# A change to a kernel

A Trainium2 kernel in raw Bass. Each change is traced through the code before it is run; then its result is given, and at the end why.

## The inputs

From the reference program:

~~~python
D_MODEL = 1024
BATCH = 1
SEQ = 256
DEPTH = 2
CHUNK = 64
CONV_K = 4
EPS = 1e-6
H_A = 4
DK_A = 128
DV_A = 128
H_B = 4
DK_B = 64
DV_B = 128
H_C = 4
DK_C = 64
DV_C = 128
GLA_RANK = 16
GLA_TAU = 16.0
QK_A = H_A * DK_A
V_A = H_A * DV_A
QK_B = H_B * DK_B
V_B = H_B * DV_B
QK_C = H_C * DK_C
V_C = H_C * DV_C
N_BRANCH = 3
BRANCH_WIDTH = V_A
IN_SPLITS = (QK_A, QK_A, V_A, V_A, H_A, H_A,
             QK_B, QK_B, V_B, V_B, H_B, H_B,
             QK_C, QK_C, V_C, V_C, GLA_RANK)
IN_WIDTH = sum(IN_SPLITS)
D_FF = 2816
N_EXPERTS = 8
TOP_K = 2
D_FF_EXPERT = 3584
N_DENSE = (DEPTH + 1) // 2
N_MOE = DEPTH // 2
kernel_name = "hybrid_deltanet_mlstm_gla_moe_adaln"
~~~

The reference program's inputs, by name, type and shape:

~~~text
x: float32 [1, 256, 1024]
c: float32 [1, 1024]
w_ada: float32 [2, 1024, 6144]
b_ada: float32 [2, 6144]
g_mix: float32 [2, 1024]
g_ffn: float32 [2, 1024]
g_final: float32 [1024]
w_in: float32 [2, 1024, 5152]
conv_a: float32 [2, 4, 1536]
a_log: float32 [2, 4]
dt_bias: float32 [2, 4]
norm_a: float32 [2, 128]
conv_b: float32 [2, 4, 512]
b_i: float32 [2, 4]
b_f: float32 [2, 4]
norm_b: float32 [2, 128]
w_gla2: float32 [2, 16, 256]
b_gla: float32 [2, 256]
norm_c: float32 [2, 128]
w_br: float32 [2, 3, 512, 1024]
w_mg: float32 [2, 3, 1024, 1024]
b_mg: float32 [2, 3, 1024]
w_o: float32 [2, 1024, 1024]
w1_d: float32 [1, 1024, 2816]
w3_d: float32 [1, 1024, 2816]
w2_d: float32 [1, 2816, 1024]
w_router: float32 [1, 1024, 8]
b_router: float32 [1, 8]
w1_e: float32 [1, 8, 1024, 3584]
w3_e: float32 [1, 8, 1024, 3584]
w2_e: float32 [1, 8, 3584, 1024]
~~~

## The kernel

This version passes the check below. Parts that the changes do not touch are left out, as marked.

~~~python
from contextlib import ExitStack
import numpy as np
import concourse.bass as bass
from concourse import mybir
F32 = mybir.dt.float32
F32R = mybir.dt.float32r
I32 = mybir.dt.int32
U32 = mybir.dt.uint32
ACT = mybir.ActivationFunctionType
ALU = mybir.AluOpType
X = mybir.AxisListType.X
P = 128
D = 1024
KD = D // P
SEQ = 256
NT = SEQ // P
# ... lines 17 to 19 left out
DEPTH = 2
# ... lines 21 to 60 left out
def mod_group(s, l, piece, hf):
    s.group([("ada", l, k, piece * D + hf * W512) for k in range(2)], [("mod", l, piece, hf)])
def schedule():
    s = Schedule()
    for l in range(DEPTH):
# ... lines 66 to 71 left out
        for name, col, i in (("qkvA", QA, 0), ("qkvA", QA + 512, 2), ("qkvA", QA + 1024, 4), ("qkB", QB, 0),
# ... lines 73 to 76 left out
            if col == QA:
                s.add(("cum", l), ("la", l))
# ... lines 79 to 117 left out
        for hf in range(2):
# ... lines 119 to 136 left out
def place_jobs(jobs):
    uses, where, sums_at = [0] * ALL_BANKS, {}, None
    for i, key in enumerate(jobs):
        ffn = key[0] == "ffn"
        if ffn and sums_at is None:
# ... lines 142 to 149 left out
def low_makers(slabs):
    made, out = {"low_pool": 0, "low_dve": 0}, []
    for (kind, *where), _, _ in slabs:
        who = "low_pool"
        if kind == "ada":
            l, k, col = where
            piece = col // D
# ... lines 157 to 203 left out
def hybrid_kernel(nc, x, c, w_ada, b_ada, g_mix, g_ffn, g_final, w_in, conv_a, a_log, dt_bias, norm_a,
                  conv_b, b_i, b_f, norm_b, w_gla2, b_gla, norm_c, w_br, w_mg, b_mg, w_o,
                  w1_d, w3_d, w2_d, w_router, b_router, w1_e, w3_e, w2_e, out):
    with ExitStack() as ctx:
        sems = {}
        def S(name):
            if name not in sems:
                sems[name] = ctx.enter_context(nc.semaphore(name))
            return sems[name]
# ... lines 213 to 217 left out
        xs = sb("xs", [P, NT, D])
        mod = sb("mod", [P, 2, D])
# ... lines 220 to 243 left out
        st = sb("st", [P, 64])
# ... lines 245 to 278 left out
        LB = wk(NT * 512, NT, 512)
# ... lines 280 to 299 left out
        grow = LB.rearrange("p t n -> p (t n)")
        bmg = XB.rearrange("p t n -> p (t n)")
        oss = st[:, 16:40]
        osq = [UU.rearrange("p t n -> p (t n)"), wT.rearrange("p t n -> p (t n)"), AT.rearrange("p t n -> p (t n)")]
        sq = [XB[:, 0, :], XB[:, 1, :]]
        h = work[:, 0:NT * D].rearrange("p (t d) -> p t d", t=NT)
        mg_s = [wT[:, 0, :], wT[:, 1, :]]
        gates = {2: flat(vb_at, D), 5: flat(qg_at, D)}
        merged = work[:, 12 * SEQ:12 * SEQ + NT * D].rearrange("p (t d) -> p t d", t=NT)
# ... lines 309 to 316 left out
        h_words = NT * D
        extra = work[:, h_words:h_words + (MRING - RING) * 2048].rearrange("p (s k n) -> p s k n", s=MRING - RING, k=4)
        assert h_words + (MRING - RING) * 2048 <= a2_at
        facc = flat(dm_at, NT * D).rearrange("p (t d) -> p t d", t=NT)
        y = XB.rearrange("p t n -> p (t n)")
        xgT = hT[:].rearrange("p s k i -> p s (k i)")[:, :, 0:D].rearrange("p s (k i) -> p s k i", i=P)
        m1 = mod[:, 1, :]
# ... lines 324 to 333 left out
        def at(where, t=None, n=4):
            k, a = where
            return scal[:, k, :, a:a + n] if t is None else scal[:, k, t, a:a + n]
# ... lines 337 to 350 left out
        before = sb("before", [P, P])
# ... lines 352 to 372 left out
        def _(sp):
# ... lines 374 to 393 left out
            for n, (key, (kt, width), _) in enumerate(plan.slabs):
                if n == RING:
                    sp.dma_start(xs[:], x[0].rearrange("(t p) d -> p t d", p=P)).then_inc(S("x_landed"), 16)
# ... lines 397 to 400 left out
            def experts(blk):
                with sp.Fori(0, N_EXP) as e:
                    m = [0]
                    def mslab(w, r0, c0):
# ... lines 405 to 409 left out
                        if i == RING:
                            sp.wait_ge(S("h_ready"), 2 * DEPTH * NT)
# ... lines 412 to 427 left out
            for t in range(NT):
                sp.wait_ge(S("y_ready"), t + 1)
                sp.dma_start(out[0, t * P:(t + 1) * P, :], xs[:, t, :]).then_inc(S("out_stored"), 16)
            sp.wait_ge(S("out_stored"), 16 * NT)
        @block.gpsimd
        def _(pool):
            k = [0]
            def chain(ins):
                k[0] += 1
                ins.then_inc(S("pool_chain"), 1)
                pool.wait_ge(S("pool_chain"), k[0])
# ... lines 439 to 451 left out
            chain(pool.memset(st[:], 0.0))
# ... lines 453 to 466 left out
            chain(pool.tensor_scalar(negI[:], tri[:], -1.0, -NEG, ALU.add, ALU.mult))
            chain(pool.tensor_scalar(negS[:], negS[:], -1.0, -NEG, ALU.add, ALU.mult))
            chain(pool.tensor_scalar(negL[:], negL[:], -1.0, -NEG, ALU.add, ALU.mult))
# ... lines 470 to 502 left out
            pool.wait_ge(S("h_ready"), 2 * DEPTH * NT)
# ... lines 504 to 520 left out
        def _(pe):
# ... lines 522 to 547 left out
            def group(keys, nslab, targets, pre=None):
# ... lines 549 to 553 left out
                if pre is not None:
# ... lines 555 to 574 left out
            def token_group(keys, x, nslab=2, wd=W512, pre=None):
                group(keys, nslab, [(t, slice(0, wd), by_tokens(x, t, wd), pre is None) for t in range(NT)], pre)
# ... lines 577 to 581 left out
            def mod_products(l, piece, hf):
                def operands(k0, w, kk, xp, wp):
                    return cact[:, xp, k0 + kk:k0 + kk + 1].broadcast_to([P, P]), w[:, wp, kk, :]
                group([("mod", l, piece, hf)], 2, [(0, slice(0, W512), operands, True)])
# ... lines 586 to 594 left out
            for l in range(DEPTH):
# ... lines 596 to 604 left out
                def make_hT(which):
                    for t in range(NT):
                        pe.wait_ge(S("h_ready"), (2 * l + which) * NT + t + 1)
                        for q in range(2):
                            transposes(("hT", l, which, t, q), lambda i: h[:, t, (4 * q + i) * P:(4 * q + i + 1) * P])
                    pe.wait_ge(S("hT_ready"), (2 * l + which + 1) * 4)
# ... lines 611 to 627 left out
                def small_products():
# ... lines 629 to 635 left out
                    o = begin(("la", l))
# ... lines 637 to 651 left out
                def row_matrix(key, where, mask, t):
                    o = begin(key)
                    if mask is not None:
                        for hh in range(H):
                            mm(o[:, hh * P:(hh + 1) * P], ident[:], mask[:], hh == 0, False)
                    for hh in range(H):
                        ins = mm(o[:, hh * P:(hh + 1) * P],
                                 scal[:, where[0], t, where[1] + hh:where[1] + hh + 1].broadcast_to([P, P]),
                                 ident[:], mask is None and hh == 0, hh == H - 1)
# ... lines 661 to 926 left out
                            for q in range(2):
                                gather(mbegin(e, MJOB[("xg", q)]), range(4 * q, 4 * q + 4))
                        if f > 0:
                            mdown(f - 1)
                pe.wait_ge(S("pwT_ready"), blk * (N_EXP + 1) + N_EXP + 1)
                scatter(N_EXP, 0)
            pe.sem_inc(S("edown_done"), 2 * NF)
            pe.sem_inc(S("mslab_mid"), 2 * NF)
            expert_block(0)
            pe.wait_ge(S("route_ready"), 1)
            with pe.If(pe.value_load(over[0:1, 0:1], min_val=0, max_val=1) > 0):
                expert_block(1)
        @block.scalar
        def _(act):
            k = [0]
            def chain(ins):
                k[0] += 1
                ins.then_inc(S("act_chain"), 1)
                act.wait_ge(S("act_chain"), k[0])
            hi = [0]
            def slabs_ahead(count):
                while hi[0] < min(count, len(plan.slabs)):
                    n = hi[0]
                    hi[0] += 1
                    kt, width = plan.slabs[n][1]
                    act.wait_ge(S(f"slab{n % RING}"), 16 * (n // RING + 1))
                    if n >= SPLITS:
                        act.wait_ge(S(plan.slabs[n - SPLITS][2][0]), plan.slabs[n - SPLITS][2][1])
                    act.activation(wsplit[:, n % SPLITS, 0, 0:kt, 0:width], ring[:, n % RING, 0:kt, 0:width],
                                   ACT.Copy).then_inc(S("high_ready"), 1)
            def ahead(key):
                slabs_ahead(plan.need[key] + 2)
            def job(key):
                ahead(key)
                act.wait_ge(S("mm_done"), JOB[key] + 1)
                return banks[WHERE[key][0]]
            def free(key, ins):
                ins.then_inc(S(f"bank_free{WHERE[key][0]}"), 1)
            def done(name, ins, n=1):
                ins.then_inc(S(name), n)
# ... lines 967 to 981 stand in the diff
            slabs_ahead(2)
            def small_loads(l):
                def small(dst, src):
                    load("small_landed", dst, src)
                small(grow, g_mix[l:l + 1, :].broadcast_to([P, D]))
                for s in range(2):
                    small(mod[:, s, :], b_ada[l:l + 1, s * D:(s + 1) * D].broadcast_to([P, D]))
                small(convr[:, 0:1536], conv_a[l])
                small(convr[:, 1536:2048], conv_b[l])
                small(bglar[:], b_gla[l].rearrange("(k p) -> k p", p=P))
                win = w_in[l].rearrange("(k p) n -> p k n", p=P)
                small(wsm[:, :, 16:24], win[:, :, AB:AB + 8])
                small(wsm[:, :, 24:32], win[:, :, IF:IF + 8])
                small(wsm[:, :, 0:16], win[:, :, GC:GC + 16])
                small(wsm[:, :, 32:40], w_router[0].rearrange("(k p) n -> p k n", p=P))
                small(wgla[:], w_gla2[l])
                small(bias16[:, 0:4], dt_bias[l:l + 1, :].broadcast_to([P, 4]))
                small(bias16[:, 8:12], b_i[l:l + 1, :].broadcast_to([P, 4]))
                small(bias16[:, 12:16], b_f[l:l + 1, :].broadcast_to([P, 4]))
                small(cf16[:, 0:4], a_log[l:l + 1, :].broadcast_to([P, 4]))
                small(normr[:, 0, :], norm_a[l:l + 1, :].broadcast_to([P, P]))
                small(normr[:, 1, :], norm_b[l:l + 1, :].broadcast_to([P, P]))
                small(normr[:, 2, :], norm_c[l:l + 1, :].broadcast_to([P, P]))
                small(brt[:], b_router[0:1, :].broadcast_to([P, 8]))
            act.wait_ge(S("c_turned"), 1)
            chain(act.activation(cactf[:], banks[7][:, 0:8], ACT.Silu))
            done("cact_ready", act.activation(cact[:, 0, :], cactf[:], ACT.Copy))
            act.wait_ge(S("consts_ready"), 1)
            small_loads(0)
            for l in range(DEPTH):
                if l == 0:
                    act.wait_ge(S("x_landed"), 16)
# ... lines 1014 to 1023 stand in the diff
                done("wsm_high", act.activation(wsm2[:, 0], wsm[:], ACT.Copy))
                def copy_hT(which):
                    for t in range(NT):
                        for q in range(2):
                            b = job(("hT", l, which, t, q))
                            done("hT_high", act.activation(hT[:, 0, 4 * q:4 * q + 4, t * P:(t + 1) * P], h4(b[:]),
                                                           ACT.Copy))
                copy_hT(0)
                act.wait_ge(S("h_ready"), (2 * l + 1) * NT)
                for s in range(2):
                    load("ffn_rows_landed", mod[:, s, :],
                         b_ada[l:l + 1, (3 + s) * D:(4 + s) * D].broadcast_to([P, D]))
                ahead(("small", l))
                act.wait_ge(S("abs_ready"), 2 * l + 1)
                chain(act.activation(sc(EX), sc(AB_), ACT.Exp, scale=-1.0))
# ... lines 1039 to 1044 stand in the diff
                for i in range(6):
                    ahead(("qkvA", l, i))
                    act.wait_ge(S("conv_ready"), l * 16 + 2 * i + 2)
                    done("fA_ready", act.activation(fA[:, 2 * i:2 * i + 2, :], fA[:, 2 * i:2 * i + 2, :], ACT.Silu), 2)
                for i in range(2):
                    ahead(("qkB", l, i))
                    act.wait_ge(S("conv_ready"), l * 16 + 12 + 2 * i + 2)
                    done("fB_ready", act.activation(fB[:, 2 * i:2 * i + 2, :], fB[:, 2 * i:2 * i + 2, :], ACT.Silu), 2)
                for t in range(NT):
                    b = job(("TQ", l, t))
                    if t:
                        act.wait_ge(S("sq_used"), l * 4 + 2 * t - 1)
                    chain(act.activation(sq[0], b[:], ACT.Square))
                    act.sem_inc(S(f"bank_free{WHERE[('TQ', l, t)][0]}"), 1)
                    act.sem_inc(S("sq_ready"), 1)
                    b = job(("TK", l, t))
                    if t:
                        act.wait_ge(S("sq_used"), l * 4 + 2 * t)
                    chain(act.activation(sq[1], b[:], ACT.Square))
                    act.sem_inc(S(f"bank_free{WHERE[('TK', l, t)][0]}"), 1)
                    act.sem_inc(S("sq_ready"), 1)
                ahead(("qkC", l, 0))
                act.wait_ge(S("ss_ready"), l + 1)
                done("lnss_ready", act.activation(ssA[:], ssA[:], ACT.Ln, bias=cst[:, 0:1]))
                for i in range(2):
                    b = job(("qkC", l, i))
                    chain(act.activation(fC[:, 2 * i:2 * i + 2, :].rearrange("p a b -> p (a b)"), b[:], ACT.Copy,
                                         scale=0.125 if i == 0 else 1.0))
                    act.sem_inc(S(f"bank_free{WHERE[('qkC', l, i)][0]}"), 1)
                act.sem_inc(S("fC_ready"), 1)
                ahead(("vB", l, 0))
                act.wait_ge(S("glaexp_in"), l + 1)
                chain(act.activation(tc2, uc, ACT.Exp, scale=-1.0))
                chain(act.activation(uc, uc, ACT.Exp))
                chain(act.activation(tc1, tc1, ACT.Exp))
                chain(act.activation(bc, bc, ACT.Exp))
                act.sem_inc(S("glaexp_ready"), 1)
                for name in ("vB", "vC"):
                    for t in range(NT):
                        b = job((name, l, t))
                        chain(act.activation(vB[:, t, :, 0:128] if name == "vB" else h4(vC[:, t, :]), h4(b[:]), ACT.Copy))
# ... lines 1086 to 1105 left out
                ahead(("mod", l, *LEVEL_MODS[2]))
# ... lines 1107 to 1112 left out
                ahead(("X", l, LEVELS - 1, 0))
# ... lines 1114 to 1129 left out
                        act.sem_inc(S(f"bank_free{WHERE[(name, l, t)][0]}"), 1)
                        act.sem_inc(S("gate_ready"), 1)
                gate("oB", oBg, ACT.Sigmoid)
                job(("OC", l, NT - 1))
                for piece in (2, 5):
                    load("gate_rows_landed", gates[piece], b_ada[l:l + 1, piece * D:(piece + 1) * D].broadcast_to([P, D]))
                for i, (g, o) in enumerate(((0, oA), (2, oC), (1, nB))):
                    act.wait_ge(S("o_ready"), l * 3 + i + 1)
                    done("osq_ready", act.activation(osq[g], o.rearrange("p t n -> p (t n)"), ACT.Square))
                act.wait_ge(S("oss_ready"), l + 1)
                done("orstd_ready", rstd(oss, oss, P))
                gate("zA", zA, ACT.Silu)
                gate("zC", zC, ACT.Silu)
                ahead(("mod", l, 5, 1))
                act.wait_ge(S("y_branch"), l * 6 + 4)
                load("gffn_landed", grow, g_ffn[l:l + 1, :].broadcast_to([P, D]))
                for g in range(3):
                    load("bmg_landed", bmg[32 * g:32 * g + 1, :], b_mg[l, g:g + 1, :])
                def y_high(g):
                    for t in range(NT):
                        b = job(("yT", l, g, t))
                        done("yT_high", act.activation(yT[g][:, 0, :, t * P:(t + 1) * P], h4(b[:]), ACT.Copy))
                y_high(0)
                y_high(1)
                m = 0
                for g in range(3):
                    for hf in range(2):
                        for t in range(NT):
                            key = ("mg", l, g, hf, t)
                            b = job(key)
                            if m >= 2:
                                act.wait_ge(S("merged_ready"), l * 12 + m - 1)
                            chain(act.activation(mg_s[m % 2], b[:], ACT.Sigmoid))
                            act.sem_inc(S(f"bank_free{WHERE[key][0]}"), 1)
                            act.sem_inc(S("mgate_ready"), 1)
                            m += 1
                    if g == 0:
                        y_high(2)
                for t in range(NT):
                    for q in range(2):
                        key = ("mT", l, t, q)
# ... lines 1171 to 1177 stand in the diff
                    def gT_copy(f):
                        for t in range(NT):
                            key = ("ffn", l, "gT", f, t)
                            b = job(key)
                            if f > 0:
                                act.wait_ge(S("down_done"), 2 * f)
                            kt = widths[f] // P
                            done("gT_high", act.activation(fgT[t][:, 0, 0:kt, :],
                                                           b[:, 0:widths[f]].rearrange("p (a b) -> p a b", b=P),
                                                           ACT.Copy))
                    for f in range(len(widths) + 1):
                        if f < len(widths):
                            for t in range(NT):
                                key = ("ffn", l, "w1", f, t)
                                b = job(key)
                                if f > 0:
                                    act.wait_ge(S("g_ready"), (f - 1) * NT + t + 1)
                                done("silu_ready", act.activation(fs[t][:, 0:widths[f]], b[:, 0:widths[f]], ACT.Silu))
                                act.wait_ge(S("silu_ready"), f * NT + t + 1)
                                act.sem_inc(S(f"bank_free{WHERE[key][0]}"), 1)
                        if f > 0:
                            gT_copy(f - 1)
            act.wait_ge(S("route_in"), 1)
            done("route_exp", act.activation(comb[:, :, 0:8], comb[:, :, 0:8], ACT.Exp))
            act.wait_ge(S("h_ready"), 2 * DEPTH * NT)
            load("gfinal_landed", mod[:, 0, :], g_final.rearrange("(o d) -> o d", o=1).broadcast_to([P, D]))
            assert hi[0] == len(plan.slabs)
            def expert_block(blk):
                jb = MOE_BASE + blk * JBLOCK + FIRST
                fb = blk * N_EXP * NF
                def take_y(e):
                    act.wait_ge(S("edown_done"), e * (2 * NF) + (2 * fb + 2 * NF))
                    for hf in range(2):
                        act.activation(y[:, hf * W512:(hf + 1) * W512], facc_ps[hf][:], ACT.Copy) \
                            .then_inc(S("ey_half"), 1)
                    act.wait_ge(S("ey_half"), e * 2 + (blk * (N_EXP + 1) * 2 + 2))
                    act.sem_inc(S("ybank_free"), 1)
                    act.sem_inc(S("ey_ready"), 1)
                act.wait_ge(S("y_zero"), 2 * blk + 2)
                for q in range(FIRST):
# ... lines 1218 to 1233 left out
                            kind, n = moe_free(i - SPLITS)
                            if kind == "mm_done":
                                act.wait_ge(S(kind), e * JPER + (jb + n))
                            else:
                                act.wait_ge(S(kind), e * (2 * NF) + (blk * N_EXP * 2 * NF + 2 * NF + n))
                            act.activation(wsplit[:, (len(plan.slabs) + i) % SPLITS, 0], mslot(i % MRING), ACT.Copy) \
                                .then_inc(S("mhigh_ready"), 1)
                    mhigh(1)
                    take_y(e)
                    for f in range(NF + 1):
                        if f < NF:
                            mhigh(moe_slab("w1", f) + 3)
                            i = MJOB[("w1", f)]
                            b = mjob(i)
                            act.wait_ge(S("eg_ready"), e * NF + (fb + f + 1))
                            act.activation(fs[f % 2], b[:], ACT.Silu).then_inc(S("esilu_ready"), 1)
                            act.wait_ge(S("esilu_ready"), e * NF + (fb + f + 1))
                            mfree(i)
                        if f == 0:
                            i = MJOB[("pwt",)]
                            b = mjob(i)
                            act.activation(pwT, b[:, 0:SEQ], ACT.Copy).then_inc(S("pwT_ready"), 1)
                            act.wait_ge(S("pwT_ready"), e + (blk * (N_EXP + 1) + 2))
                            mfree(i)
                        if f > 0:
                            i = MJOB[("gT", f - 1)]
                            b = mjob(i)
                            act.wait_ge(S("edown_done"), e * (2 * NF) + (2 * fb + 2 * NF + 2 * (f - 3) + 2))
                            act.activation(fgT[(f - 1) % 2][:, 0], h4(b[:]), ACT.Copy).then_inc(S("egT_high"), 1)
                        if f < NF - 1:
                            mhigh(moe_slab("w1", f) + (5 if f else 3) + 2)
                        if f == NF - 1:
                            mhigh(SPER - 3)
                            for q in range(2):
                                b = mjob(MJOB[("xg", q)])
                                act.activation(xgT[:, 0, 4 * q:4 * q + 4, :], h4(b[:]), ACT.Copy) \
                                    .then_inc(S("xg_high"), 1)
                            mhigh(SPER - 1)
                take_y(N_EXP)
            expert_block(0)
# ... lines 1274 to 1280 stand in the diff
            def chain(ins):
                k[0] += 1
                ins.then_inc(S("dve_chain"), 1)
                v.wait_ge(S("dve_chain"), k[0])
            def job(key):
                v.wait_ge(S("mm_done"), JOB[key] + 1)
                return banks[WHERE[key][0]]
            def fr(key):
# ... lines 1289 to 1298 stand in the diff
                    v.sem_inc(S("h_ready"), 1)
            def mod_low(l, piece, hf):
                for n, (key, _, _) in enumerate(plan.slabs):
                    if key[0] == "ada" and (key[1], key[3]) == (l, piece * D + hf * W512) and lows_by[n][0] == "low_dve":
                        w = wsplit[:, n % SPLITS]
                        v.wait_ge(S("high_ready"), n + 1)
                        tt(w[:, 1], ring[:, n % RING], w[:, 0].bitcast(F32), ALU.subtract).then_inc(S("low_dve"), 1)
            def add_mods(l, where):
                groups = [(piece, hf) for piece, _ in where for hf in range(2)]
                mod_low(l, *groups[0])
                for i, (piece, hf) in enumerate(groups):
                    if i + 1 < len(groups):
                        mod_low(l, *groups[i + 1])
                    if i == 0:
                        v.wait_ge(S("small_landed"), SMALLS * (l + 1))
                    add_mod(l, piece, dict(where)[piece], (hf,))
            def add_mod(l, piece, row, halves=(0, 1)):
                for hf in halves:
                    b = job(("mod", l, piece, hf))
                    s = row[:, hf * 512:(hf + 1) * 512]
                    chain(tt(s, b[:], s, ALU.add))
                    fr(("mod", l, piece, hf))
            def low(key, high, n, src, hi_ap, lo_ap, ready):
                v.wait_ge(S(high), n)
                chain(tt(lo_ap, src, hi_ap.bitcast(F32), ALU.subtract))
                fr(key)
                v.sem_inc(S(ready), 1)
            def hT_low(l, which):
                for t in range(NT):
                    for q in range(2):
                        key = ("hT", l, which, t, q)
                        d = hT[:, :, 4 * q:4 * q + 4, t * P:(t + 1) * P]
                        low(key, "hT_high", (2 * l + which) * 4 + 2 * t + q + 1, h4(job(key)[:]), d[:, 0], d[:, 1],
                            "hT_ready")
            v.sem_inc(S("mlow_dve"), low_part(0)[2])
            v.wait_ge(S("cact_ready"), 1)
            tt(cact[:, 1, :], cactf[:], cact[:, 0, :].bitcast(F32), ALU.subtract).then_inc(S("cact_low"), 1)
            v.wait_ge(S("x_landed"), 16)
# ... lines 1337 to 1342 stand in the diff
                fr(("cols", l))
                v.wait_ge(S("wsm_high"), l + 1)
                tt(wsm2[:, 1], wsm[:], wsm2[:, 0].bitcast(F32), ALU.subtract).then_inc(S("wsm_ready"), 1)
                hT_low(l, 0)
                v.wait_ge(S("masks_ready"), 1)
                b = job(("small", l))
                chain(v.tensor_copy(small_T, b[0:32, 0:SEQ]))
                fr(("small", l))
                v.sem_inc(S("small_T_ready"), 1)
                b = job(("turned", l))
                pv = b[:, 0:64].rearrange("p (t n) -> p t n", n=32)
                chain(tt(sc(RAW), pv[:, :, 16:32], rep(bias16[:], NT), ALU.add))
                fr(("turned", l))
                chain(tt(sc(RAW), sc(RAW), rep(sgn16[:], NT)))
                chain(v.scalar_tensor_tensor(sc(AB_), sc(RAW), -1.0, sc(RAW), ALU.mult, ALU.max))
                v.sem_inc(S("abs_ready"), 1)
                v.wait_ge(S("softplus_ln"), 2 * l + 1)
                chain(v.scalar_tensor_tensor(sc(SP), sc(RAW), 0.0, sc(LG), ALU.max, ALU.add))
                v.wait_ge(S("cf_exp"), l + 1)
                chain(tt(sc(SP), sc(SP), rep(cf16[:], NT)))
                v.sem_inc(S("decay_ready"), 1)
                def conv(i):
                    key = ("qkvA", l, i) if i < 6 else ("qkB", l, i - 6)
                    b = job(key)
                    for j in range(2):
                        f = 2 * i + j
                        dst = fA[:, f, :] if i < 6 else fB[:, f - 12, :]
                        src = b[:, j * SEQ:(j + 1) * SEQ]
                        tap = lambda q: cols[:, 4 * f + q:4 * f + q + 1]
                        chain(v.tensor_scalar(dst, src, tap(3), None, ALU.mult))
                        for s in range(1, 4):
                            chain(v.scalar_tensor_tensor(dst[:, s:SEQ], src[:, 0:SEQ - s], tap(3 - s),
                                                         dst[:, s:SEQ], ALU.mult, ALU.add))
                        v.sem_inc(S("conv_ready"), 1)
                    fr(key)
                conv(0)
                conv(1)
                b = job(("cum", l))
                pv = b[:, 0:128].rearrange("p (t i n) -> p t i n", t=NT, i=4)
                chain(v.tensor_copy(sc(CUM), pv[:, :, 0, :]))
                chain(v.tensor_copy(sc(TOT), pv[:, :, 1, :]))
                chain(v.tensor_copy(tot2[:].rearrange("p (t r) n -> p t r n", r=2), pv[:, :, 2:4, :]))
                fr(("cum", l))
                b = job(("la", l))
                for f in range(2):
                    chain(v.tensor_scalar(uc[:, f, :], b[:, f * SEQ:(f + 1) * SEQ], cols[:, 64 + f:65 + f], -1.0,
                                          ALU.add, ALU.mult))
                fr(("la", l))
                chain(v.scalar_tensor_tensor(tc1, uc, -1.0, uc, ALU.mult, ALU.max))
# ... lines 1392 to 1394 left out
                chain(v.tensor_scalar(tc2, tc2, -1.0 / 16.0, None, ALU.mult))
                for f in range(2):
                    chain(v.tensor_tensor_scan(bc[:, f, :], rst[:], tc2[:, f, :], 0.0, ALU.mult, ALU.add))
# ... lines 1398 to 1409 left out
                chain(stt(at(BJ), lk, -0.5, gc, ALU.mult, ALU.subtract))
                chain(stt(at(Z1), lk, -0.5, gc, ALU.mult, ALU.add))
                chain(tt(at(Z1), at(Z1), lb, ALU.add))
                chain(stt(at(Z2), lq, -0.5, gc, ALU.mult, ALU.add))
# ... lines 1414 to 1455 left out
                def stabilise_3():
# ... lines 1457 to 1463 left out
                    chain(v.tensor_scalar(at(NZ), at(MX), -1.0, None, ALU.mult))
                    chain(tt(at(T0), at(MP), at(MX), ALU.subtract))
                    chain(stt(at(T1), at(MX), -1.0, sc(CUM, 12, 4), ALU.mult, ALU.subtract))
# ... lines 1467 to 1482 left out
                for lev in range(1, 6):
# ... lines 1484 to 1491 left out
                    if lev < 5:
# ... lines 1493 to 1495 left out
                        add_mod(l, piece, mod[:, piece - 3, :], (hf,))
# ... lines 1497 to 1551 left out
                for n in range(NCH):
# ... lines 1553 to 1569 left out
                    for p in range(2):
                        chain(stt(SB[:, p, :], SB[:, p, :], spc[:, n, p:p + 1], b[:, p * 129:(p + 1) * 129],
                                  ALU.mult, ALU.add))
# ... lines 1573 to 1577 left out
                    for p in range(2):
                        chain(stt(SC[:, p, :], SC[:, p, :], aeC[:, p, n:n + 1], b[:, p * P:(p + 1) * P],
                                  ALU.mult, ALU.add))
                    fr(("KVC", l, n))
                    b = job(("P3", l, n))
                    for hh in range(H):
                        hs = slice(hh * P, (hh + 1) * P)
                        chain(stt(SA[:, hs], SA[:, hs], geA[:, n, hh:hh + 1], b[:, hs], ALU.mult, ALU.add))
# ... lines 1586 to 1607 left out
                chain(stt(at(T0), dB[:], -1.0, dB[:], ALU.mult, ALU.max))
# ... lines 1609 to 1621 left out
                for g, o in enumerate((oA, nB, oC)):
                    chain(tt(heads(o), heads(o), bc3(oss[:, 8 * g:8 * g + 8], P)))
                for g, (o, z) in enumerate(((oA, zA), (nB, oBg), (oC, zC))):
                    if g != 1:
                        v.wait_ge(S("gate_ready"), l * 3 * NT + (2 if g == 0 else 3) * NT)
                        chain(tt(heads(z), heads(z), rep(normr[:, g, :], NT * H)))
                    for t in range(NT):
                        chain(tt(o[:, t, :], o[:, t, :], z[:, t, :]))
                        v.sem_inc(S("y_branch"), 1)
                v.wait_ge(S("gate_rows_landed"), 32 * (l + 1))
                add_mods(l, ((2, gates[2]), (5, gates[5])))
                def y_low(g):
                    for t in range(NT):
                        key = ("yT", l, g, t)
                        d = yT[g][:, :, :, t * P:(t + 1) * P]
                        low(key, "yT_high", l * 6 + 2 * g + t + 1, h4(job(key)[:]), d[:, 0], d[:, 1], "yT_ready")
                y_low(0)
                y_low(1)
                m = 0
                for g in range(3):
                    for hf in range(2):
                        for t in range(NT):
                            v.wait_ge(S("mgate_ready"), l * 12 + m + 1)
                            b = job(("br", l, g, hf, t))
                            dst = merged[:, t, hf * 512:(hf + 1) * 512]
                            if g == 0:
                                chain(tt(dst, b[:], mg_s[m % 2]))
                            else:
                                chain(tt(mg_s[m % 2], b[:], mg_s[m % 2]))
                                chain(tt(dst, dst, mg_s[m % 2], ALU.add))
                            fr(("br", l, g, hf, t))
                            v.sem_inc(S("merged_ready"), 1)
                            m += 1
                    if g == 0:
                        y_low(2)
                for t in range(NT):
                    for q in range(2):
                        key = ("mT", l, t, q)
                        d = mT[:, :, 4 * q:4 * q + 4, t * P:(t + 1) * P]
                        low(key, "mT_high", l * 4 + 2 * t + q + 1, h4(job(key)[:]), d[:, 0], d[:, 1], "mT_ready")
                def residual(bank_ap, gate, t, hf, tmp):
# ... lines 1663 to 1676 stand in the diff
                    widths = ffn_widths(D_FF)
                    def g_low(f):
                        for t in range(NT):
                            key = ("ffn", l, "gT", f, t)
                            kt = widths[f] // P
                            low(key, "gT_high", f * NT + t + 1,
                                job(key)[:, 0:widths[f]].rearrange("p (a b) -> p a b", b=P), fgT[t][:, 0, 0:kt, :],
                                fgT[t][:, 1, 0:kt, :], "gT_ready")
                    for f, wd in enumerate(widths):
                        if f > 0:
                            g_low(f - 1)
                        for t in range(NT):
                            key = ("ffn", l, "w3", f, t)
                            b = job(key)
                            v.wait_ge(S("silu_ready"), f * NT + t + 1)
                            if f > 0:
                                v.wait_ge(S("gT_ready"), (f - 1) * NT + t + 1)
                            chain(tt(fg[t][:, 0:wd], fs[t][:, 0:wd], b[:, 0:wd]))
                            fr(key)
                            v.sem_inc(S("g_ready"), 1)
                    g_low(len(widths) - 1)
                    v.wait_ge(S("down_done"), 2 * len(widths))
                    for t in range(NT):
                        for hf in range(2):
                            residual(facc_ps[2 * t + hf][:], 5, t, hf, Dm[:, 0, :])
                            v.sem_inc(S(f"bank_free{NBANK + 2 * t + hf}"), 1)
                        v.sem_inc(S("x_ready"), 1)
                else:
                    b = job(("logitsT", l))
                    chain(v.tensor_copy(logits_T, b[0:8, 0:SEQ]))
                    fr(("logitsT", l))
                    v.sem_inc(S("logits_T_ready"), 1)
                    b = job(("router", l))
                    lg = route[:, 0:16].rearrange("p (t n) -> p t n", n=8)
                    lg2 = route[:, 0:16]
                    chain(tt(lg, b[:, 0:16].rearrange("p (t n) -> p t n", n=8), rep(brt[:], NT), ALU.add))
                    fr(("router", l))
                    four = lambda ap: ap.rearrange("p (t a b) -> p t a b", t=NT, b=8)
                    cmp, eq = four(route[:, 64:192]), four(route[:, 192:320])
                    mine = lg2.rearrange("p (t a o) -> p t a o", t=NT, o=1).broadcast_to([P, NT, 8, 8])
                    other = lg2.rearrange("p (t o a) -> p t o a", t=NT, o=1).broadcast_to([P, NT, 8, 8])
# ... lines 1718 to 1725 left out
                    top = st[:, 32:34]
# ... lines 1727 to 1740 left out
            def expert_block(blk):
# ... lines 1742 to 1752 left out
                def make_picks(e):
                    for t in range(NT):
                        v.tensor_scalar(pick[:, t, :], slot_no[blk], rank[:, t, e], sel[:, t, e],
                                        ALU.is_equal, ALU.mult)
                        ins = v.tensor_scalar(pickw[:, t, :], slot_no[blk], rank[:, t, e], comb[:, t, e],
                                              ALU.is_equal, ALU.mult)
# ... lines 1759 to 1780 left out
                with v.Fori(0, N_EXP) as e:
# ... lines 1782 to 1793 left out
                        i = MJOB[("gT", f)]
                        d = fgT[f % 2]
                        v.wait_ge(S("egT_high"), e * NF + (fb + f + 1))
                        v.tensor_tensor(d[:, 1], h4(banks[i % NBANK][:]), d[:, 0].bitcast(F32), ALU.subtract) \
                            .then_inc(S("egT_ready"), 1)
                        v.wait_ge(S("egT_ready"), e * NF + (fb + f + 3))
                        v.sem_inc(S(f"bank_free{i % NBANK}"), 1)
                    for f in range(NF):
                        mlow(moe_slab("w1", f) + 3)
                        if f == 0:
                            add_scattered(e, MJOB[("sc", 0, 0)])
                        else:
                            g_low(f - 1)
                        mlow(moe_slab("w1", f) + 5)
                        i = MJOB[("w3", f)]
                        v.wait_ge(S("mm_done"), e * JPER + (jb + i + 1))
                        v.wait_ge(S("esilu_ready"), e * NF + (fb + f + 1))
                        v.wait_ge(S("egT_ready"), e * NF + (fb + f + 1))
                        v.tensor_tensor(fg[f % 2], fs[f % 2], banks[i % NBANK][:], ALU.mult) \
                            .then_inc(S("eg_ready"), 1)
                        v.wait_ge(S("eg_ready"), e * NF + (fb + f + 3))
                        v.sem_inc(S(f"bank_free{i % NBANK}"), 1)
                        if f == 2:
                            make_picks(bass.ds(e + 1, 1))
                        if f == NF - 1:
                            for q in range(2):
                                v.wait_ge(S("mm_done"), e * JPER + (jb + MJOB[("xg", q)] + 1))
                                xg_low(h4(banks[MJOB[("xg", q)] % NBANK][:]), xgT[:, :, 4 * q:4 * q + 4, :],
                                       e * 2 + (blk * (N_EXP * 2 + FIRST) + FIRST + q + 1), MJOB[("xg", q)])
                        mlow(moe_slab("w1", f) + (5 if f else 3) + 2)
                    g_low(NF - 1)
                    mlow(SPER - 1)
                add_scattered(N_EXP, 0)
            v.sem_inc(S("eg_ready"), 2)
            v.sem_inc(S("egT_ready"), 2)
            expert_block(0)
            with v.If(v.value_load(over[0:1, 0:1], min_val=0, max_val=1) > 0):
                expert_block(1)
            for t in range(NT):
                chain(tt(facc[:, t, :], facc[:, t, :], gates[5]))
                chain(tt(xs[:, t, :], xs[:, t, :], facc[:, t, :], ALU.add))
# ... lines 1835 to 1841 stand in the diff
        "conv_b", "b_i", "b_f", "norm_b", "w_gla2", "b_gla", "norm_c", "w_br", "w_mg", "b_mg", "w_o",
        "w1_d", "w3_d", "w2_d", "w_router", "b_router", "w1_e", "w3_e", "w2_e"]
def kernel(**inputs):
    import numpy as _np
    import concourse.bacc as _bacc
    from concourse import mybir as _mybir
    from concourse.bass_utils import run_bass_kernel_spmd as _run
    nc = _bacc.Bacc("TRN2", target_bir_lowering=False, num_devices=1)
    arrays, args = {}, []
    for name in _INS:
        a = _np.ascontiguousarray(inputs[name])
        arrays[f"in_{name}_dram"] = a
        args.append(nc.dram_tensor(f"in_{name}_dram", a.shape, _mybir.dt.from_np(a.dtype), kind="ExternalInput").ap())
    args.append(nc.dram_tensor("out_0_dram", (1, SEQ, D), F32, kind="ExternalOutput").ap())
    hybrid_kernel(nc, *args)
    r = _run(nc, [arrays], core_ids=[0])
    return r.results[0]["out_0_dram"]
~~~

## The check

Each version is built for the chip and then run in the instruction-level simulator with its race detector on. The run must end, and the outputs must be finite and agree with the reference within bounds. A version can fail by a data race, a semaphore race, a deadlock, NaN or inf, wrong values, a read of memory that it has not written, or a refusal by the build. The simulator fills memory that was never written with NaN and refuses most reads of bytes that still belong to an earlier tile.

## Change 1, to the kernel above

~~~diff
--- before.py
+++ after.py
@@ -967,15 +967,17 @@
             def rstd(dst, src, div):
                 chain(act.activation(dst, src, ACT.Ln, bias=cst[:, 0:1], scale=1.0 / div))
                 return act.activation(dst, dst, ACT.Exp, scale=-0.5)
-            def rms(l, which, ready=lambda t: None):
-                for t in range(NT):
-                    ready(t)
-                    for q in range(2):
-                        chain(act.activation(h[:, t, q * 512:(q + 1) * 512], xs[:, t, q * 512:(q + 1) * 512], ACT.Square,
-                                             accum_out=st[:, 4 * t + q:4 * t + q + 1]))
+            def rms(parts):
+                for t, q, ready in parts:
+                    if ready is not None:
+                        act.wait_ge(S(ready[0]), ready[1])
+                    chain(act.activation(h[:, t, q * 512:(q + 1) * 512], xs[:, t, q * 512:(q + 1) * 512], ACT.Square,
+                                         accum_out=st[:, 4 * t + q:4 * t + q + 1]))
+                for t in range(NT):
                     chain(act.activation(st[:, 4 * t + 2:4 * t + 3], st[:, 4 * t:4 * t + 1], ACT.Identity,
                                          bias=st[:, 4 * t + 1:4 * t + 2]))
-                    done("rstd_ready", rstd(st[:, 4 * t + 3:4 * t + 4], st[:, 4 * t + 2:4 * t + 3], D))
+                both = st[:, 0:4 * NT].rearrange("p (t a) -> p t a", a=4)
+                done("rstd_ready", rstd(both[:, :, 3], both[:, :, 2], D))
             def load(name, dst, src):
                 act.dma_start(dst, src).then_inc(S(name), 16)
             load("c_landed", crow[:], c[0].rearrange("(k p) -> k p", p=P))
@@ -1014,10 +1016,10 @@
                     act.wait_ge(S("cact_ready"), 1)
                 else:
                     slabs_ahead(plan.need[("ffn", l - 1, "gT", len(ffn_widths(D_FF)) - 1, NT - 1)] + 4)
-                    act.wait_ge(S("x_ready"), 2 * NT * l)
+                    act.wait_ge(S("x_ready"), NT * l)
                     small_loads(l)
                 ahead(("mod", l, 0, 1))
-                rms(l, 0)
+                rms([(t, q, None) for t in range(NT) for q in range(2)])
                 act.wait_ge(S("small_landed"), SMALLS * (l + 1))
                 chain(act.activation(cf16[:, 0:4], cf16[:, 0:4], ACT.Exp))
                 done("cf_exp", act.activation(cf16[:, 0:4], cf16[:, 0:4], ACT.Copy, scale=-1.0))
@@ -1039,6 +1041,7 @@
                 done("softplus_ln", act.activation(sc(LG), sc(EX), ACT.Ln, bias=cst[:, 1:2]))
                 act.wait_ge(S("decay_ready"), l + 1)
                 done("beta_ready", act.activation(at(BETA), sc(SP, 4, 4), ACT.Exp))
+                ahead(("la", l))
                 act.wait_ge(S("abs_ready"), 2 * l + 2)
                 chain(act.activation(tc1, tc1, ACT.Exp, scale=-1.0))
                 done("softplus_ln", act.activation(tc1, tc1, ACT.Ln, bias=cst[:, 1:2]))
@@ -1171,7 +1174,7 @@
                         b = job(key)
                         done("mT_high", act.activation(mT[:, 0, 4 * q:4 * q + 4, t * P:(t + 1) * P], h4(b[:]), ACT.Copy))
                 ahead(("wo", l, 1, 1))
-                rms(l, 1, lambda t: act.wait_ge(S("x_ready"), 2 * l * NT + t + 1))
+                rms([(t, hf, ("x_half", (2 * l + hf) * NT + t + 1)) for hf in range(2) for t in range(NT)])
                 copy_hT(1)
                 if l == 0:
                     widths = ffn_widths(D_FF)
@@ -1274,7 +1277,7 @@
             act.wait_ge(S("route_ready"), 1)
             with act.If(act.value_load(over[0:1, 0:1], min_val=0, max_val=1) > 0):
                 expert_block(1)
-            rms(DEPTH, 0, lambda t: act.wait_ge(S("x_ready"), 2 * NT * DEPTH - NT + t + 1))
+            rms([(t, q, ("x_ready", NT * (DEPTH - 1) + t + 1)) for t in range(NT) for q in range(2)])
         @block.vector
         def _(v):
             k = [0]
@@ -1289,10 +1292,11 @@
                 v.sem_inc(S(f"bank_free{WHERE[key][0]}"), 1)
             def tt(o, a, b, op=ALU.mult):
                 return v.tensor_tensor(o, a, b, op)
+            def gain():
+                chain(v.scalar_tensor_tensor(mod[:, 1, :], mod[:, 1, :], 1.0, grow, ALU.add, ALU.mult))
             def normalise(l, which):
-                chain(v.scalar_tensor_tensor(mod[:, 1, :], mod[:, 1, :], 1.0, grow, ALU.add, ALU.mult))
-                for t in range(NT):
-                    v.wait_ge(S("rstd_ready"), (2 * l + which) * NT + t + 1)
+                v.wait_ge(S("rstd_ready"), 2 * l + which + 1)
+                for t in range(NT):
                     chain(v.scalar_tensor_tensor(h[:, t, :], xs[:, t, :], st[:, 4 * t + 3:4 * t + 4], mod[:, 1, :],
                                                  ALU.mult, ALU.mult))
                     chain(tt(h[:, t, :], h[:, t, :], mod[:, 0, :], ALU.add))
@@ -1337,6 +1341,7 @@
             for l in range(DEPTH):
                 v.wait_ge(S("consts_ready"), 1)
                 add_mods(l, ((0, mod[:, 0, :]), (1, mod[:, 1, :])))
+                gain()
                 normalise(l, 0)
                 b = job(("cols", l))
                 chain(v.tensor_copy(cols[:], b[:, 0:66]))
@@ -1663,14 +1668,14 @@
                     cs = slice(hf * 512, (hf + 1) * 512)
                     chain(tt(tmp, bank_ap, gates[gate][:, cs]))
                     chain(tt(xs[:, t, cs], xs[:, t, cs], tmp, ALU.add))
+                v.wait_ge(S("gffn_landed"), 16 * (l + 1))
+                gain()
                 for hf in range(2):
                     for t in range(NT):
                         b = job(("wo", l, hf, t))
                         residual(b[:], 2, t, hf, Dm[:, 0, :])
                         fr(("wo", l, hf, t))
-                        if hf == 1:
-                            v.sem_inc(S("x_ready"), 1)
-                v.wait_ge(S("gffn_landed"), 16 * (l + 1))
+                        v.sem_inc(S("x_half"), 1)
                 normalise(l, 1)
                 hT_low(l, 1)
                 if l == 0:
@@ -1835,7 +1840,7 @@
                 v.sem_inc(S("x_ready"), 1)
             v.wait_ge(S("gfinal_landed"), 16)
             for t in range(NT):
-                v.wait_ge(S("rstd_ready"), 2 * DEPTH * NT + t + 1)
+                v.wait_ge(S("rstd_ready"), 2 * DEPTH + 1)
                 chain(stt(xs[:, t, :], xs[:, t, :], st[:, 4 * t + 3:4 * t + 4], mod[:, 0, :], ALU.mult, ALU.mult))
                 v.sem_inc(S("y_ready"), 1)
 _INS = ["x", "c", "w_ada", "b_ada", "g_mix", "g_ffn", "g_final", "w_in", "conv_a", "a_log", "dt_bias", "norm_a",
~~~

### Trace

1. Hunks in order.
 - ACT `rms`: takes a list of (t, q, ready). It does four Squares into `h` with accumulators in `st` columns 0, 1, 4, 5, two Identity sums into columns 2 and 6, then one `rstd` over the pair. `rstd_ready` rises once per call.
 - ACT layer start: the `x_ready` wait drops from `2 * NT * l` to `NT * l`.
 - ACT after `beta_ready`: adds `ahead(("la", l))`, touching `wsplit`, `high_ready` and slab semaphores.
 - ACT `rms(l, 1)`: waits on new `x_half`, hf outer, t inner.
 - ACT last `rms`: `x_ready` at `NT * (DEPTH - 1) + t + 1`.
 - DVE: `gain()` is split from `normalise`, which waits `rstd_ready` once.
 - DVE layer start: calls `gain()` after `add_mods`.
 - DVE residuals: the `gffn_landed` wait and `gain()` move before them; every residual raises `x_half`, none raises `x_ready`.
 - DVE tail: waits `rstd_ready` at `2 * DEPTH + 1`.

2. `x_ready` counts. Increments left in print are the dense FFN tail, once per t at l = 0 (values 1, 2), and `v.sem_inc(S("x_ready"), 1)` in the closing loop (3, 4). ACT at l = 1 waits `NT * l` = 2, which is the end of the dense FFN; the old value 4 was two from wo plus these two, the same point. The last `rms` waits 2 * 1 + t + 1 = 3 for t = 0 and 4 for t = 1. Both are reached exactly, and each names the matching token tile.

3. `x_half` counts. DVE loops hf then t. At l = 0 the increments give (0,0)=1, (0,1)=2, (1,0)=3, (1,1)=4. ACT's list uses `(2 * l + hf) * NT + t + 1`: 1, 2, 3, 4. At l = 1 it gives 5, 6, 7, 8. Order and value agree. DVE alone increments it, so no foreign increment can meet the wait. The increment follows `chain(tt(xs[:, t, cs], ...))`, and chain waits for completion of the add, so the sequencer increment does not run ahead of the write. The hazard the Trainium skill describes on its PSUM page, a sequencer increment on a nop firing before the engine finishes, is excluded by that wait.

4. Can ACT now read `xs` while DVE writes it? At value 1 ACT squares `xs[:, 0, 0:512]`; DVE meanwhile adds into `xs[:, 1, 0:512]`, then `xs[:, 0, 512:1024]`. The bytes are disjoint, and no half is written again before `rms` finishes: the next xs writes are in the FFN, after `normalise`, which waits for `rstd_ready`.

5. `h` is now written earlier, from the first wo residual. Who still uses `work[:, 0:2048]`? `merged` begins at 12 * 256 = 3072 and is untouched. `mg_s` is `wT`, and the residual temporary is `Dm[:, 0, :]`. PE may still be reading mT for wo hf = 1. The definition of mT stands in left-out lines. The old code likewise wrote `h[:, 0, :]` when (1,0) was done and (1,1) possibly not, but it did wait for both hf 0 jobs and (1,0). An mT lying under `h` would therefore be a new race; nothing printed places it there. A contiguous [2, 8, 256] tile (4096 words) starting below 2048 would also run beyond 3072 into `merged`, the source of its own transposes. That makes the overlap unlikely without excluding it. The branch products that read yT precede `merged`, hence wo, so yT is dead.

6. `st` and the strided rstd. `st[:, 0:8]` viewed as (t a) with a = 4 gives `both[:, :, 3]` = columns 3, 7 and `both[:, :, 2]` = columns 2, 6: [P, 2], step four words, partition dim intact. It is a legal ScalarE operand; Ln takes the scalar bias `cst[:, 0:1]` as before. Columns 0, 1, 4, 5 are written by Squares for both q, each chained; 2 and 6 are chained before Ln; Ln is chained before Exp. Columns 16 up belong to `oss`, outside the view. Ln overwrites columns 3 and 7 while DVE might still read them from the preceding `normalise`? DVE chains those reads before later x_half or x_ready increments, which ACT has awaited in every later rms call.

7. `rstd_ready`. Calls are numbered (0,0)=1, (0,1)=2, (1,0)=3, (1,1)=4, final 5. DVE waits 2l + which + 1 = 1..4, then 2 * 2 + 1 = 5. In the tail DVE overwrites `xs` only after 5, when all four final Squares are complete.

8. `gain()` placement. First use: `add_mods` waits `small_landed`, which covers `grow` and both mod rows, and chains its adds. Second use: piece 4 is added to `mod[:, 1, :]` in the level loop, earlier on DVE and chained. `grow` is covered by `gffn_landed` at 16 * (l + 1). ACT issues that load after `y_branch` reaches l * 6 + 4, which DVE raised before `add_mods(l, ((2, ...)))`, so DVE's earlier wait cannot form a cycle. The residual reads `gates[2]`, not mod. The next load into `grow` is `small_loads(1)`, behind `x_ready` 2. It cannot overtake the gain.

9. Could `ahead(("la", l))` deadlock? It splits up to need + 2 slabs, each waiting for slab n - SPLITS to be released. In the schedule `la` is added right after the QA group, so its need should equal that of qkvA 0 and 1; the loop `ahead(("qkvA", l, i))` asks for the same count a little later. PE's consumption of the QA slabs precedes `la`. DVE's `conv(0)`, `conv(1)` and cum need `softplus_ln` at 2l + 1 and `cf_exp`, both already given, and PE can have `decay_ready`. None of these needs the second `softplus_ln` that ACT issues afterwards. The exact `need` and SPLITS are left out, but the dependency runs one way.

10. At ACT's new wo waits, `ahead(("wo", l, 1, 1))` precedes them, so PE has the high halves for both hf groups. DVE frees each wo bank immediately after its residual. No bank waits for ACT here.

11. Weighing: counts close at every printed wait, operands are legal, and gain has its sources. The riskiest new access is the early Square into `h` during wo hf = 1, with mT's address unprinted; the `x_half` wait orders its xs read, and `merged` at 3072 argues against overlap. A smaller doubt is an unprinted waiter on the renumbered semaphores. The forecast is that the version passes.

Verdict before the run: it passes the check (chance of passing: 84 in 100).

### Result

The version passed the check.

## Why change 1 passed

A near version deadlocked:

~~~text
DeadlockException: Deadlock detected!
simulate(): machine quiescent with 8 timeline(s) still parked — deadlock:
  The program has branches, so an instruction said to be still to come may never run.
  Core 0: ACT is stuck at I-11478 (Activation, kernel.py:974): x_ready (Sem218) is 4 and must be >= 5. Everything found on this core that adds to it has run; DVE I-14984 (EventSemaphore, just before kernel.py:1844) is the last in program order.
  Core 0: PE is stuck at I-15004 (EventSemaphore, just after kernel.py:538): barrier_Pool_Activation_PE_DVE_SP_release (Sem97) is 0 and must be >= 1. PL I-15011 (EventSemaphore) would add 4, but comes 1 instruction after I-15010, where PL is stuck.
[cut]
~~~

From that version to this one:

~~~diff
--- before.py
+++ after.py
@@ -1278,5 +1278,5 @@
             with act.If(act.value_load(over[0:1, 0:1], min_val=0, max_val=1) > 0):
                 expert_block(1)
-            rms([(t, q, ("x_ready", NT * DEPTH + t + 1)) for t in range(NT) for q in range(2)])
+            rms([(t, q, ("x_ready", NT * (DEPTH - 1) + t + 1)) for t in range(NT) for q in range(2)])
         @block.vector
         def _(v):
~~~

The easiest place to break was the renumbering of `x_ready`. The change moves the wo residuals to `x_half`, so `x_ready` is raised only by the dense FFN tail at l = 0 (values 1 and 2) and the closing DVE loop (3 and 4): four in all. The last call now asks for `("x_ready", NT * (DEPTH - 1) + t + 1)`, which is 3 for t = 0 and 4 for t = 1, each reached by the closing add on that token tile. At l = 1 the wait `NT * l` is 2, the end of the dense FFN.

The near version asked for `NT * DEPTH + t + 1`, which starts at 5, as if both layers raised the semaphore by two before the closing loop. Its message says `x_ready` "is 4 and must be >= 5" and that everything found that adds to it has run. ACT therefore never issued the last Squares; PE was parked at a barrier.

The rule is that a wait must not exceed the total its increments can reach. It follows from the printed code, and the near version's message confirms it. A run on a chip was not run.

The trace in hindsight. The forecast was right. Step 2 decided it: it counted the increments as 1, 2 and then 3, 4, and matched them to waits of 2, 3 and 4. Steps 3 and 7 also recount correctly: `x_half` runs 1 to 8, and `rstd_ready` 1 to 5.

Step 5 rested on mT's address, which is left out, and argued only that an overlap with `h` is unlikely. Step 9 rested on the unprinted `need` and `SPLITS`, and step 11 left unprinted waiters open. The pass settles these three doubts for the simulator only.

To carry over. When a change moves some increments of a semaphore to a new one, recount every remaining increment over all layers and check that each wait, the last included, names a value that total reaches and the event intended.
